# A change to a kernel

A Trainium2 kernel in raw Bass. Each change is traced through the code before it is run; then its result is given, and at the end why.

## The inputs

From the reference program:

~~~python
D_MODEL = 1024
BATCH = 1
SEQ = 1024
DEPTH = 1
MLSTM_HEADS = 4
MLSTM_HEAD_DIM = 256
MLSTM_WIDTH = MLSTM_HEADS * MLSTM_HEAD_DIM
MLSTM_CHUNK = 64
CONV_WIDTH = 4
ATTN_GROUPS = ((128, 1), (512, 4), (2048, 16))
N_GROUPS = len(ATTN_GROUPS)
HEADS_PER_GROUP = 4
ATTN_HEAD_DIM = 128
ATTN_HEADS = N_GROUPS * HEADS_PER_GROUP
ATTN_QKV_WIDTH = ATTN_HEADS * ATTN_HEAD_DIM
ATTN_OUT_WIDTH = HEADS_PER_GROUP * ATTN_HEAD_DIM
ROPE_DIM = ATTN_HEAD_DIM // 4
ROPE_THETA = 500000.0
EPS = 1e-6
IN_SPLITS = (MLSTM_WIDTH, MLSTM_WIDTH, MLSTM_WIDTH, MLSTM_WIDTH, MLSTM_HEADS, MLSTM_HEADS,
             ATTN_QKV_WIDTH, ATTN_QKV_WIDTH, ATTN_QKV_WIDTH, ATTN_OUT_WIDTH, D_MODEL, D_MODEL)
IN_WIDTH = sum(IN_SPLITS)
kernel_name = 'hybrid_mlstm_dilated_attn_block'
_drawn_inputs = setup_inputs
def setup_inputs(seed: int = 0) -> dict:
    key = jax.random.key(seed)
    ks = jax.random.split(key, 20)
    f32 = jnp.float32
    def nrm(k, shape, s):
        return jax.random.normal(k, shape, f32) * s
    x = nrm(ks[0], (BATCH, SEQ, D_MODEL), 1.0)
    c = nrm(ks[1], (BATCH, D_MODEL), 1.0)
    positions = (jax.random.randint(ks[2], (BATCH, 1), 0, 1024) + jnp.arange(SEQ)[None, :]).astype(jnp.int32)
    w_ada = nrm(ks[3], (DEPTH, D_MODEL, 3 * D_MODEL), D_MODEL ** -0.5)
    b_ada = nrm(ks[4], (DEPTH, 3 * D_MODEL), 0.02)
    g_norm = 1.0 + nrm(ks[5], (DEPTH, D_MODEL), 0.02)
    w_in = nrm(ks[6], (DEPTH, D_MODEL, IN_WIDTH), D_MODEL ** -0.5)
    b_igate = nrm(ks[7], (DEPTH, MLSTM_HEADS), 0.1)
    b_fgate = 3.0 + 3.0 * jax.random.uniform(ks[8], (DEPTH, MLSTM_HEADS), f32)
    w_conv = nrm(ks[9], (DEPTH, CONV_WIDTH, MLSTM_WIDTH), CONV_WIDTH ** -0.5)
    b_conv = nrm(ks[10], (DEPTH, MLSTM_WIDTH), 0.02)
    w_q_mlstm = nrm(ks[11], (DEPTH, MLSTM_HEADS, MLSTM_HEAD_DIM, MLSTM_HEAD_DIM), MLSTM_HEAD_DIM ** -0.5)
    w_k_mlstm = nrm(ks[12], (DEPTH, MLSTM_HEADS, MLSTM_HEAD_DIM, MLSTM_HEAD_DIM), MLSTM_HEAD_DIM ** -0.5)
    g_mlstm_head = 1.0 + nrm(ks[13], (DEPTH, MLSTM_HEADS, MLSTM_HEAD_DIM), 0.02)
    skip_mlstm = 1.0 + nrm(ks[14], (DEPTH, MLSTM_WIDTH), 0.02)
    w_out_mlstm = nrm(ks[15], (DEPTH, MLSTM_WIDTH, D_MODEL), MLSTM_WIDTH ** -0.5)
    w_out_attn = nrm(ks[16], (DEPTH, ATTN_OUT_WIDTH, D_MODEL), ATTN_OUT_WIDTH ** -0.5)
    w_out = nrm(ks[17], (DEPTH, D_MODEL, D_MODEL), D_MODEL ** -0.5)
    g_final = 1.0 + nrm(ks[18], (D_MODEL,), 0.02)
    return {'x': x, 'c': c, 'positions': positions, 'w_ada': w_ada, 'b_ada': b_ada,
            'g_norm': g_norm, 'w_in': w_in, 'b_igate': b_igate, 'b_fgate': b_fgate,
            'w_conv': w_conv, 'b_conv': b_conv, 'w_q_mlstm': w_q_mlstm, 'w_k_mlstm': w_k_mlstm,
            'g_mlstm_head': g_mlstm_head, 'skip_mlstm': skip_mlstm, 'w_out_mlstm': w_out_mlstm,
            'w_out_attn': w_out_attn, 'w_out': w_out, 'g_final': g_final}
def setup_inputs(seed=0):
    import zlib
    import numpy as np
    out = dict(_drawn_inputs(seed))
    spreads = {}
    factors = {'g_norm': 3.55,
     'b_igate': 64.0,
     'b_conv': 5.349,
     'g_mlstm_head': 64.0,
     'skip_mlstm': 24.437,
     'g_final': 8.685}
    for name, (base, spread) in spreads.items():
        noise = np.random.default_rng([zlib.crc32(name.encode()), seed]).standard_normal(out[name].shape)
        drawn = base * np.exp(spread * noise) if base else spread * noise
        out[name] = __import__('jax').numpy.asarray(drawn.astype(out[name].dtype))
    for name, factor in factors.items():
        out[name] = (out[name] * factor).astype(out[name].dtype)
    return out
~~~

## The kernel

This version passes the check below. Parts that the changes do not touch are left out, as marked.

~~~python
from contextlib import ExitStack
import numpy as np
import concourse.bass as bass
from concourse import mybir
F32, F32R, I32 = mybir.dt.float32, mybir.dt.float32r, mybir.dt.int32
ACT, ALU, AX = mybir.ActivationFunctionType, mybir.AluOpType, mybir.AxisListType
P = 128
D = 1024
S = 1024
KT = D // P
HALF = 512
HEADS, DH = 4, 256
NCH = S // P
GROUPS = 3
DIL = (1, 4, 16)
ROPE, THETA = 32, 500000.0
EPS = 1e-6
NEG = -1e30
SCALE = 128.0 ** -0.5
KSCALE = DH ** -0.5
# ... lines 21 to 27 stand in the diff
        self.eng, self.sem, self.base, self.per, self.n = eng, sem, turn * per_turn, per_turn, 0
    def __call__(self, ins):
        self.n += 1
        ins.then_inc(self.sem, 1)
        self.eng.wait_ge(self.sem, self.base + self.n)
    def end(self):
        assert not self.per or self.n == self.per, self.n
def order(ap, g, lo=0, n=S):
    return ap[:, lo:lo + n].rearrange("p (u r) -> p r u", r=DIL[g])
def stored(ap, g, lo=0, n=S):
    d = DIL[g]
    return ap.rearrange("p (r u) -> p r u", r=d)[:, :, lo // d:(lo + n) // d]
def build(nc, a, out):
    with ExitStack() as top:
        def sem(name):
            return top.enter_context(nc.semaphore(name))
        def sb(name, shape, dt=F32, ctx=top):
            return ctx.enter_context(nc.sbuf_tensor(name, shape, dt))
        def dram(name, shape):
            return nc.dram_tensor(name, shape, F32, kind="Internal").ap()
        ps = top.enter_context(nc.psum_tensor("banks", [P, 8, HALF], F32))
# ... lines 49 to 57 left out
        ident = sb("ident", [P, P])
# ... lines 59 to 61 left out
        h_hi = sb("h_hi", [P, KT, S], F32R)
# ... lines 63 to 84 left out
        kept = [sem("kept0"), sem("kept1")]
        tile_in = [sem(f"tile_in{k}") for k in range(KT + HEADS)]
        w_split, pool_s, proj = sem("w_split"), sem("pool_split"), sem("proj")
# ... lines 88 to 95 left out
        stages = [setup(nc, a, sem, ps, locals()), mix(nc, a, sem, ps, locals()), merge(nc, a, sem, ps, locals()), finish(nc, a, out, sem, ps, locals())]
# ... lines 97 to 114 left out
        def _(dve):
            for stage in stages:
                stage["vector"](dve)
def buffers(sb, ctx, table):
    return {name: sb(name, shape, dt, ctx) for name, shape, dt in table}
RING = [("wraw", [P, 2, D], F32), ("whi", [P, 2, D], F32R), ("wlo", [P, 2, D], F32R)]
# ... lines 121 to 127 stand in the diff
    ("s_mprev", [HEADS, NCH], F32), ("s_wlast", [HEADS, NCH], F32),
]
STREAM = [
    ("qa", [P, 2, 2, S], F32),
    ("num1", [P, S], F32),
]
MIXING = [
# ... lines 135 to 137 left out
    ("turn", [P, 2, 3 + S], F32),
    ("cv", [P, S], F32), ("sg", [P, S], F32), ("xc", [P, 2, S], F32),
    ("wqk", [P, 2, 2, DH], F32), ("ew", [P, NCH, P], F32), ("dec", [P, NCH], F32),
    ("wqk_lo", [P, 2, 2, DH], F32R),
    ("qm", [P, 2, S], F32), ("km", [P, 2, S], F32),
    ("sw", [P, 2, P], F32), ("kw", [P, 2, DH], F32), ("cst", [P, 2, DH + 1], F32),
    ("hin", [P, DH + 1], F32), ("hnb", [P, DH + 1], F32), ("small", [P, 4], F32), ("vr", [P, 6, NCH], F32),
    ("vt", [P, NCH, P], F32), ("sm", [P, 2, 2, 2 * P], F32), ("pT", [P, 2, 2, P], F32),
    ("nm", [P, 2, 2], F32), ("st", [P, GROUPS, NCH, 2], F32), ("ct", [P, GROUPS, NCH, 2], F32), ("cw", [P, 4, GROUPS, NCH], F32),
    ("cosT", [ROPE, S], F32), ("sinT", [ROPE, S], F32),
]
FINISHING = [
# ... lines 150 to 172 stand in the diff
    def sync(sp):
        def load_ada(j):
            if j >= NADA:
                sp.wait_ge(ada_used, j - NADA + 1)
            src = a["w_ada_cols"][j] if j < 2 * KT else a["w_ada_gate"][(j - 2 * KT) * P:(j - 2 * KT + 1) * P, :]
            sp.dma_start(wada[:, j % NADA, :], src).then_inc(ada_in[j % NADA], 16)
        sp.dma_start(crow[:, 0, :], a["c_row"].broadcast_to([P, D])).then_inc(c_in, 16)
        sp.dma_start(cc[:, 0, :], a["c_cols"]).then_inc(c_in, 16)
        for t in range(NCH):
            sp.dma_start(x_raw[:, t, :], a["x"][t * P:(t + 1) * P, :]).then_inc(tile_in[t], 16)
# ... lines 183 to 186 left out
        T["first_weights"](sp, range(0, 2))
        for j in range(2 * KT, 3 * KT):
            load_ada(j)
            if j == 2 * KT + 2:
                T["first_weights"](sp, range(2, AHEAD))
        sp.wait_ge(ada_used, 3 * KT)
        sp.dma_start(acc_d, acc_g[:]).then_inc(setup_out, 16)
        sp.wait_ge(rows_ready, 4)
        sp.dma_start(rows_d.rearrange("h q s -> h q s"), xnT[0:HEADS, 0:4, :]).then_inc(setup_out, 16)
        sp.dma_start(r1_d, xnT[0:HEADS, 4, :]).then_inc(setup_out, 16)
        sp.dma_start(wi_d, wlast[0:HEADS, :]).then_inc(setup_out, 16)
        sp.wait_ge(setup_out, 64)
    def gpsimd(pool):
        nc.gpsimd.memset(zero[:], 0.0).then_inc(pool_s, 1)
        nc.gpsimd.memset(ident[:], 0.0).then_inc(pool_s, 1)
        nc.gpsimd.memset(band[:], 0.0).then_inc(pool_s, 1)
        nc.gpsimd.memset(diag[:], 0.0).then_inc(pool_s, 1)
        nc.gpsimd.memset(halfpi[:], PI / 2).then_inc(pool_s, 1)
        nc.gpsimd.memset(starts[:], 1.0).then_inc(pool_s, 1)
        nc.gpsimd.memset(mprev[:], 0.0).then_inc(pool_s, 1)
        pool.wait_ge(pool_s, 7)
        nc.gpsimd.affine_select(out=ident[:], in_=ident[:], compare_op=ALU.not_equal, fill=1.0, base=0,
                                pattern=[[-1, P]], channel_multiplier=1).then_inc(consts, 1)
        nc.gpsimd.affine_select(out=band[:, 0:P], in_=band[:, 0:P], compare_op=ALU.is_ge, fill=NEG, base=0,
                                pattern=[[1, P]], channel_multiplier=-1).then_inc(consts, 1)
        nc.gpsimd.affine_select(out=band[:, P:], in_=band[:, P:], compare_op=ALU.is_ge, fill=NEG, base=0,
                                pattern=[[-1, P]], channel_multiplier=1).then_inc(consts, 1)
        nc.gpsimd.affine_select(out=diag[:], in_=diag[:], compare_op=ALU.is_ge, fill=NEG, base=0,
                                pattern=[[-1, P]], channel_multiplier=1).then_inc(consts, 1)
        nc.gpsimd.memset(starts[:, 0::P], 0.0).then_inc(consts, 1)
# ... lines 217 to 249 stand in the diff
        act.dma_start(gb[:], a["gate_bias"]).then_inc(small_in, 16)
        act.dma_start(gw_raw[:], a["w_gates"].rearrange("p (k c) -> p k c", k=KT)).then_inc(gw_in, 16)
        act.wait_ge(c_in, 32)
        A(crow[:, 1, :], crow[:, 0, :], ACT.Sigmoid).then_inc(c_sig, 1)
        A(cc[:, 1, :], cc[:, 0, :], ACT.Sigmoid).then_inc(c_sig, 1)
        act.wait_ge(small_in, 64)
        for t in range(NCH):
            act.wait_ge(tile_in[t], 16)
            if t:
                act.wait_ge(x_sq, t)
            A(sq[:], x_raw[:, t, :], ACT.Square, accum_out=xs[:, 0, t:t + 1]).then_inc(x_sq, 1)
        act.wait_ge(x_var, 1)
        step(A(xs[:, 2, :], xs[:, 1, :], ACT.Ln))
# ... lines 263 to 288 stand in the diff
        dve.wait_ge(c_sig, 2)
        v.tensor_tensor(crow[:, 1, :], crow[:, 0, :], crow[:, 1, :], ALU.mult).then_inc(c_silu, 1)
        v.tensor_tensor(cc[:, 1, :], cc[:, 0, :], cc[:, 1, :], ALU.mult).then_inc(c_silu, 1)
        dve.wait_ge(c_silu, 2)
        dve.wait_ge(small_in, 64)
        def modulation(k):
            for j in (2, 1):
                n = 2 * k + 2 - j
                dve.wait_ge(ada_in[n % NADA], 16 * (n // NADA + 1))
                if n:
                    dve.wait_ge(ada_used, n)
                v.tensor_tensor_reduce(crow[:, 2, :], wada[:, n % NADA, :], crow[:, 1, :], 1.0,
                                       bc[:, (j - 1) * KT + k:(j - 1) * KT + k + 1], ALU.mult, ALU.add, ms[:, j, k:k + 1])\
# ... lines 302 to 316 stand in the diff
        r, w = xs[:, 3, :], xs[:, 4, :]
        step(v.tensor_tensor(w, r, r, ALU.mult))
# ... lines 319 to 335 stand in the diff
            part = wada[:, n % NADA, :]
            dve.wait_ge(ada_in[n % NADA], 16 * (n // NADA + 1))
            if k:
                dve.wait_ge(ada_used, n)
                v.scalar_tensor_tensor(acc_g[:], part, cc[:, 1, k:k + 1], acc_g[:], ALU.mult, ALU.add).then_inc(ada_used, 1)
            else:
                v.tensor_scalar(acc_g[:], part, cc[:, 1, 0:1], None, ALU.mult).then_inc(ada_used, 1)
        row = lambda j: xnT[0:HEADS, j, :]
        by_chunk = lambda j: row(j).rearrange("p (c t) -> p c t", c=NCH)
        dve.wait_ge(gate_abs, 1)
        dve.wait_ge(consts, 6)
        step(v.tensor_scalar(row(7), ps[32:32 + HEADS, 2:4, :], gb[32:32 + HEADS, 1:2], 0.0, ALU.add, ALU.min))
        dve.wait_ge(gate_ls, 1)
        step(v.tensor_tensor(row(7), row(7), row(2), ALU.subtract))
        step(v.tensor_tensor_scan(row(5), starts[:], row(7), 0.0, ALU.mult, ALU.add))
        step(v.tensor_tensor_scan(row(2), row(7), row(0), 0.0, ALU.add, ALU.max))
        step(v.tensor_tensor(row(4), row(5), row(2), ALU.subtract))
        step(v.tensor_copy(mprev[:, 1:NCH], row(2)[:, P - 1:S - P:P]))
        step(v.tensor_tensor(by_chunk(1), by_chunk(4), mprev[:].unsqueeze(2).broadcast_to([HEADS, NCH, P]), ALU.add))
        v.tensor_copy(wlast[:], row(1)[:, P - 1::P]).then_inc(rows_ready, 1)
        v.tensor_scalar(row(2), row(2), -1.0, None, ALU.mult).then_inc(rows_ready, 1)
        v.tensor_tensor(row(0), row(0), row(5), ALU.subtract).then_inc(rows_ready, 1)
        dve.wait_ge(rows_ready, 3)
        v.tensor_tensor(by_chunk(3), by_chunk(0), by_chunk(4)[:, :, P - 1:P].broadcast_to([HEADS, NCH, P]), ALU.add)\
            .then_inc(rows_ready, 1)
        dve.wait_ge(rope_abs, 2)
# ... lines 362 to 380 stand in the diff
                if k == KT - 1:
                    mm.then_inc(g_ready, 1)
    return {"sync": sync, "gpsimd": gpsimd, "tensor": tensor, "scalar": scalar, "vector": vector}
def three_pass(t_, out, w_hi, w_lo, x_hi, x_lo, first, last):
    t_.matmul(out, w_hi, x_hi, start=first, stop=False)
    t_.matmul(out, w_hi, x_lo, start=False, stop=False)
    return t_.matmul(out, w_lo, x_hi, start=False, stop=last)
def mix(nc, a, sem, ps, T):
    ident, zero, band, diag, h_hi, h_lo = (T[n] for n in ("ident", "zero", "band", "diag", "h_hi", "h_lo"))
    rows_d, r1_d, wi_d, stat_d, coef_d, um_d, ua_d = (T[n] for n in ("rows_d", "r1_d", "wi_d", "stat_d", "coef_d", "um_d", "ua_d"))
    w_in, um_out, kept, w_split, pool_s, proj = (T[n] for n in ("w_in", "um_out", "kept", "w_split", "pool_s", "proj"))
    out_used, masked, p_kept, pv_kept, ua_done, ua_out = (T[n] for n in ("out_used", "masked", "p_kept", "pv_kept", "ua_done", "ua_out"))
    wraw, whi, wlo, qa, num1 = (T["kept_on"][n] for n in ("wraw", "whi", "wlo", "qa", "num1"))
    v1, og, hpa, hp, hc, gr, turn, cv, sg, xc, wqk, ew, dec, wqk_lo, qm, km, sw, kw, cst, hin, hnb, small, vr, vt, sm, pT, nm, st, ct, cw, \
        cosT, sinT = T["mixing"].values()
    DVE_STEPS = 68
    xc_hi, xc_lo, wqk_hi = T["xc_hi"], T["xc_lo"], T["wqk_hi"]
    M0, M1, M2, A0, A1, A2 = (ps[:, b, :] for b in range(2, 8))
# ... lines 399 to 406 left out
    e_arg, e_exp, turned, turned_kept, qk_out, qk_kept = (sem(n) for n in ("e_arg", "e_exp", "turned", "turned_kept", "qk_out", "qk_kept"))
    sk_out, sw_done, num_out, inter_kept, num_kept, gated = (sem(n) for n in ("sk_out", "sw_done", "num_out", "inter_kept", "num_kept", "gated"))
    squares, upd_out, state_done, var_done, ln_done, normed = (sem(n) for n in ("squares", "upd_out", "state_done", "var_done", "ln_done", "normed"))
# ... lines 410 to 424 left out
    def sync(sp):
        ahead = a["w_all"][AHEAD:AHEAD + HEADS * MAIN].rearrange("(i n) p c -> i n p c", n=MAIN)
        def weigh_groups(i):
# ... lines 428 to 433 left out
            for g in range(GROUPS):
                sp.dma_start(cb[g], coef_d[g:g + 1, :].broadcast_to([P, S])).then_inc(cb_in[g], 16)
        sp.dma_start(hpa[:], a["head_params"]).then_inc(hp_in, 16)
        for b in range(2):
            sp.sem_inc(um_out[b], 16)
        sp.sem_inc(ua_out, 16)
        with sp.Fori(0, HEADS) as i:
# ... lines 441 to 443 left out
            sp.dma_start(ew[:].rearrange("p c t -> p (c t)"), r1_d[bass.ds(i, 1), :].broadcast_to([P, S])).then_inc(e_in, 16)
# ... lines 445 to 461 left out
    def gpsimd(pool):
        pool.sem_inc(w_split, 2)
        with pool.Fori(0, HEADS) as i:
            for n in range(MAIN):
                raw, hi, lo = wraw[:, n % 2, :], whi[:, n % 2, :], wlo[:, n % 2, :]
                pool.wait_ge(proj, i * 2 * MAIN + 2 * n + 2)
                pool.wait_ge(w_in[n % 2], (i * (MAIN // 2) + n // 2 + 1) * 16)
                nc.gpsimd.tensor_tensor(hi, raw, zero[:].broadcast_to([P, D]), ALU.add).then_inc(pool_s, 1)
                pool.wait_ge(pool_s, i * MAIN + n + 1)
                nc.gpsimd.tensor_tensor(lo, raw, hi.bitcast(F32), ALU.subtract).then_inc(w_split, 1)
                if n == 3:
                    pool.wait_ge(wqk_in, (i + 1) * 16)
                    pool.wait_ge(ua_done, i + 1)
                    flat = lambda w: w[:].rearrange("p j k e -> p (j k e)")
                    nc.gpsimd.tensor_tensor(flat(wqk_hi), flat(wqk), zero[:].broadcast_to([P, D]), ALU.add).then_inc(wqk_split, 1)
                    pool.wait_ge(wqk_split, i * 2 + 1)
                    nc.gpsimd.tensor_tensor(flat(wqk_lo), flat(wqk), flat(wqk_hi).bitcast(F32), ALU.subtract).then_inc(wqk_split, 1)
    def blocks(g, tile):
# ... lines 480 to 486 stand in the diff
                pe.wait_ge(kept[h], i * MAIN + n + 1)
                for k in range(KT):
                    mm = three_pass(t_, ps[:, h, :], whi[:, n % 2, k * P:(k + 1) * P], wlo[:, n % 2, k * P:(k + 1) * P],
                                    h_hi[:, k, h * HALF:(h + 1) * HALF], h_lo[:, k, h * HALF:(h + 1) * HALF],
                                    k == 0, k == KT - 1)
                mm.then_inc(proj, 1)
            def chunk_kept(n):
                for h in range(2):
                    pe.wait_ge(kept[h], i * MAIN + n + 2)
            def turn_chunk(n):
# ... lines 497 to 500 left out
                for j in range(2):
                    m = (n - VA) * 2 + j
                    pe.wait_ge(turned_kept, i * 8 + m + 1)
                    for c in range(4):
                        mm = t_.transpose((A0, A1)[j][:, c * P:(c + 1) * P], tn[n % 2][:, (4 * j + c) * P:(4 * j + c + 1) * P],
                                          ident[:])
                    mm.then_inc(turned, 1)
            def head_qk(js):
# ... lines 509 to 511 left out
                for j in js:
                    pe.wait_ge(qk_kept, i * 8 + j + 1)
                    w, e, h = j // 4, j // 2 % 2, j % 2
                    for d in range(2):
                        tok = slice(h * HALF, (h + 1) * HALF)
                        mm = three_pass(t_, (M0, M1)[h], wqk_hi[:, w, d, e * P:(e + 1) * P], wqk_lo[:, w, d, e * P:(e + 1) * P],
                                        xc_hi[:, d, tok], xc_lo[:, d, tok], d == 0, d == 1)
                    mm.then_inc(qk_out, 1)
            def scores_and_keys(c):
# ... lines 521 to 526 left out
                for d in range(2):
                    mm = t_.transpose(M0[:, P + d * P:P + (d + 1) * P], km[:, d, cs], ident[:])
                mm.then_inc(sk_out, 1)
            def numerator(c):
# ... lines 531 to 534 left out
                for d in range(2):
                    mm = t_.matmul(M2[:, 0:DH + 1], qm[:, d, c * P:(c + 1) * P], cst[:, d, :], start=(d == 0), stop=(d == 1))
                mm.then_inc(num_out, 1)
            def state_update(c):
                pe.wait_ge(num_kept, i * 8 + c + 2)
                for d in range(2):
                    mm = t_.matmul((M1, M2)[d][:, 0:DH + 1], kw[:, c % 2, d * P:(d + 1) * P], v1[:, c, 0:DH + 1],
                                   start=True, stop=True)
                mm.then_inc(upd_out, 1)
            def turn_output():
                pe.wait_ge(normed, i + 2)
                for j in range(4):
                    if j == 3:
                        pe.wait_ge(out_used, i * 4 + 5)
                    for c in range(4):
                        mm = t_.transpose((M0, M1, M2, M0)[j][:, c * P:(c + 1) * P],
                                          og[:, 4 * (j % 2) + c, (j // 2) * P:(j // 2 + 1) * P], ident[:])
                    mm.then_inc(out_turned, 1)
            def turn_values(g):
                chunk_kept(8 + 3 * g)
                pe.wait_ge(turned_kept, i * 8 + 10)
                pe.wait_ge(p_kept, i * 12 + 4 * g + 1)
                pe.wait_ge(pv_kept, i * 12 + 4 * g + 1)
                for j in range(2):
                    for c in range(4):
                        k = 4 * j + c
                        mm = t_.transpose((A1, A2)[j][:, c * P:(c + 1) * P], tn[g % 2][:, k * P:(k + 1) * P], ident[:])
                    mm.then_inc(v_turned, 1)
            def attend(g, x):
                if x == 0:
                    turn_values(g)
                if x < 4:
                    pe.wait_ge(roped, i * 6 + 2 * g + 2)
                    pe.wait_ge(masked, i * 24 + 8 * g + 2 * x + 1)
                    for u in range(2):
                        t, b = 2 * x + u, blocks(g, 2 * x + u)
                        mm = t_.matmul(A0[:, u * 2 * P:u * 2 * P + b * P], qa[:, g % 2, 0, t * P:(t + 1) * P],
                                       qa[:, g % 2, 1, (t + 1 - b) * P:(t + 1) * P], start=True, stop=True)
                    mm.then_inc(score_out, 1)
                if x >= 2:
# ... lines 575 to 577 left out
                    for u in range(2):
                        t, b = 2 * (x - 2) + u, blocks(g, 2 * (x - 2) + u)
                        for j in range(b):
                            mm = t_.matmul(A2[:, u * P:(u + 1) * P], vt[:, t + 1 - b + j, :], pT[:, u, j, :],
                                           start=(j == 0), stop=(j == b - 1))
                    mm.then_inc(pv_out, 1)
                if 1 <= x <= 4:
# ... lines 585 to 587 left out
                    for u in range(2):
                        for j in range(blocks(g, 2 * (x - 1) + u)):
                            mm = t_.transpose(A1[:, (2 * u + j) * P:(2 * u + j + 1) * P],
                                              sm[:, (x - 1) % 2, u, j * P:(j + 1) * P], ident[:])
                    mm.then_inc(p_turned, 1)
            for n in range(MAIN):
# ... lines 594 to 608 left out
                if n == 2:
                    pe.wait_ge(gr_in, (i + 1) * 16)
                    pe.wait_ge(pv_kept, i * 12 + 1)
                    t_.matmul(A2[:, 0:4 * NCH], gr[:], ident[0:4 * NCH, 0:4 * NCH], start=True, stop=True).then_inc(hc_turned, 1)
                if 0 <= c < NCH - 1:
                    state_update(c)
                    scores_and_keys(c + 1)
                if n == 15:
                    turn_output()
                if n >= 9:
# ... lines 619 to 626 stand in the diff
            def keep(n, h):
                act.wait_ge(proj, i * 2 * MAIN + 2 * n + h + 5)
                src, fn = ps[:, h, :], ACT.Copy
                tok = slice(h * HALF, (h + 1) * HALF)
                if n < 2:
                    if n == 1 and h == 0:
                        act.wait_ge(ua_done, i + 1)
                    dst = tn[n][:, tok]
                elif n < QKV:
                    if n < 4 and h == 0:
                        act.wait_ge(conv_done, i * 2 + n - 1)
                    dst, fn = tn[n % 2][:, tok], (ACT.Copy if n < OA else ACT.Sigmoid)
                elif n < ZA:
                    g, j = (n - QKV) // 3, (n - QKV) % 3
                    dst = stored(tn[g % 2] if j == 2 else qa[:, g % 2, j, :], g, h * HALF, HALF)
# ... lines 642 to 652 left out
                A(dst, src, fn).then_inc(kept[h], 1)
            def z_sigmoid(n):
                act.wait_ge(kept[0], i * MAIN + n + 2)
                act.wait_ge(kept[1], i * MAIN + n + 2)
# ... lines 657 to 664 left out
            def xc_high(q):
                act.wait_ge(xc_done, i * 2 + q + 1)
                A(xc_hi[:, q, :], xc[:, q, :], ACT.Copy).then_inc(xc_high_done, 1)
            def head_keep(js):
                for j in js:
                    w, e, h = j // 4, j // 2 % 2, j % 2
                    act.wait_ge(qk_out, i * 8 + j + 1)
                    A((qm, km)[w][:, e, h * HALF:(h + 1) * HALF], (M0, M1)[h], ACT.Copy,
                      scale=KSCALE if w else 1.0).then_inc(qk_kept, 1)
            def intra_weights():
                act.wait_ge(e_arg, i + 1)
                act.wait_ge(hc_turned, i + 1)
                A(hc[:, 0, :], A2[:, 0:NCH], ACT.Copy).then_inc(hc_done, 1)
                A(hc[:, 1:4, :], A2[:, NCH:4 * NCH].rearrange("p (q c) -> p q c", q=3), ACT.Exp).then_inc(hc_done, 1)
                act.wait_ge(dec_in, (i + 1) * 16)
                A(dec[:], dec[:], ACT.Exp).then_inc(hc_done, 1)
# ... lines 681 to 684 left out
            def inter(c):
# ... lines 686 to 689 left out
                A(hin[:], M2[:, 0:DH + 1], ACT.Copy, scale=hc[:, 1, c:c + 1]).then_inc(inter_kept, 1)
                act.wait_ge(gated, i * 8 + c + 1)
                A(hin[:, 0:DH], og[:, c, :], ACT.Square, accum_out=vr[:, 0, c:c + 1]).then_inc(squares, 1)
            def rstd():
                act.wait_ge(var_done, i + 1)
                A(vr[:, 2, :], vr[:, 1, :], ACT.Ln).then_inc(act_s, 1)
                act.wait_ge(act_s, i + 1)
                A(vr[:, 3, :], vr[:, 2, :], ACT.Exp, scale=-0.5).then_inc(ln_done, 1)
            def attend(g, x):
                if x >= 2:
                    s = x - 2
                    act.wait_ge(pv_out, i * 12 + 4 * g + s + 1)
                    A(num[g][:, 2 * P * s:2 * P * (s + 1)], A2[:, 0:2 * P], ACT.Copy).then_inc(pv_kept, 1)
                if x < 4:
                    act.wait_ge(max_done, i * 12 + 4 * g + x + 1)
                    for u in range(2):
                        b = blocks(g, 2 * x + u)
                        A(sm[:, x % 2, u, 0:b * P], sm[:, x % 2, u, 0:b * P], ACT.Exp, bias=nm[:, x % 2, u:u + 1],
                          accum_out=st[:, g, 2 * x + u, 1:2]).then_inc(exp_done, 1)
            for n in range(MAIN):
                c, g = n - 7, (n - 9) // 3
                if n == ZB:
                    act.wait_ge(ct_arg, i + 1)
                    A(cw[:, 1], cw[:, 1], ACT.Exp).then_inc(ct_exp, 1)
# ... lines 714 to 934 left out
def merge(nc, a, sem, ps, T):
    h_hi, h_lo, um_d, ua_d, mg_d, zero = (T[n] for n in ("h_hi", "h_lo", "um_d", "ua_d", "mg_d", "zero"))
    w_in, um_out, kept, tile_in, w_split, pool_s, proj = (T[n] for n in ("w_in", "um_out", "kept", "tile_in", "w_split", "pool_s", "proj"))
# ... lines 938 to 989 left out
    def tensor(pe):
        def product(l, at, j, bank_free, k0, kn, x_hi, x_lo, x_done=None):
            pe.wait_ge(w_split, at + (SPLIT0 + 1))
            for h in range(2):
                bank_free(h)
                for k in range(kn):
                    if x_done is not None and h == 0:
                        pe.wait_ge(x_done, k0 + k + 1)
                    mm = three_pass(nc.tensor, ps[:, 2 * j + h, :], whi[:, l % 2, k * P:(k + 1) * P], wlo[:, l % 2, k * P:(k + 1) * P],
# ... lines 999 to 1001 left out
        def gates(l, at, m):
            for j in range(2):
                def sigmoid_read(h):
                    if isinstance(m, int) and m == 0:
                        if j == 0:
                            pe.wait_ge(kept[h], HEADS * MAIN + 1)
# ... lines 1008 to 1029 left out
    def scalar(act):
        A = nc.scalar.activation
        def sigmoids(m, b, j, at):
            for h in range(2):
                act.wait_ge(proj, 2 * at + (PROJ0 + h + 1))
                A(qa[:, b, j, h * HALF:(h + 1) * HALF], ps[:, 2 * j + h, :], ACT.Sigmoid).then_inc(sig_done, 1)
        def split_high(ks):
            for k in ks:
                act.wait_ge(tile_in[k], 32 if k < KT else 16)
                A(b_hi[:, k, :], b_raw[:, k, :], ACT.Copy).then_inc(b_hi_done, 1)
        act.sem_inc(mg_out, 16)
# ... lines 1041 to 1049 left out
        for k in range(KT):
# ... lines 1051 to 1054 left out
            A(h_hi[:, k, :], raw_lo[:, k, :], ACT.Copy).then_inc(w_hi_done, 1)
        act.wait_ge(merged_half, 4 * KT + 4)
        act.dma_start(mg_d[KT - 1], mg[:]).then_inc(mg_out, 16)
    def vector(dve):
        v = nc.vector
        def merge_tile(m, b, at):
            for h in range(2):
                tok = slice(h * HALF, (h + 1) * HALF)
                sa, sc = qa[:, b, 0, tok], qa[:, b, 1, tok]
                dve.wait_ge(sig_done, 4 * m + 4)
                dve.wait_ge(proj, 2 * at + (PROJ0 + h + 1))
                if h == 0:
                    dve.wait_ge(mg_out, 16 * m + 16)
                v.tensor_tensor(mg[:, tok], sa, ps[:, 4 + h, :], ALU.mult).then_inc(dve_s, 1)
                v.tensor_tensor(sc, sc, ps[:, 6 + h, :], ALU.mult).then_inc(merged_half, 1)
                dve.wait_ge(dve_s, 2 * m + (h + 1))
                dve.wait_ge(merged_half, 4 * m + (2 * h + 5))
                v.tensor_tensor(mg[:, tok], mg[:, tok], sc, ALU.add).then_inc(merged_half, 1)
        def w_out_low(ks):
            for k in ks:
                dve.wait_ge(w_hi_done, k + 1)
                v.tensor_tensor(h_lo[:, k, :], raw_lo[:, k, :], h_hi[:, k, :].bitcast(F32), ALU.subtract).then_inc(w_lo_done, 1)
        dve.sem_inc(merged_half, 4)
        for k in range(KB):
            dve.wait_ge(b_hi_done, k + 1)
            v.tensor_tensor(b_lo[:, k, :], b_raw[:, k, :], b_hi[:, k, :].bitcast(F32), ALU.subtract).then_inc(b_lo_done, 1)
# ... lines 1081 to 1088 left out
def finish(nc, a, out, sem, ps, T):
    mg_d, acc_d, w_hi, w_lo, zero = (T[n] for n in ("mg_d", "acc_d", "h_hi", "h_lo", "zero"))
    w_lo_done, mg_out, merged_half, proj, sig_done = (T[n] for n in ("w_lo_done", "mg_out", "merged_half", "proj", "sig_done"))
    m_hi, m_lo, gate, gf, bg, ones, xt, y, junk, sc = T["finishing"].values()
    mg = T["kept_on"]["num1"]
    mr = T["kept_on"]["qa"][:, 0].rearrange("p b (k c) -> p b k c", k=KT)
    gate_in, ones_set, gate_out = sem("gate_in"), sem("ones_set"), sem("gate_out")
    gate_kept = sem("gate_kept")
    row_in, m_in, x_in = sem("row_in"), [sem("m_in0"), sem("m_in1")], [sem("xr_in0"), sem("xr_in1")]
    m_hi_done, m_split, prod, added = (sem(n) for n in ("m_hi_done", "m_split", "prod", "added"))
    sq_done, ln_done, var_done, y_done, act_s, dve_s = (sem(n) for n in ("sq_done", "lnf_done", "varf_done", "y_done", "act_fin", "dve_fin"))
    y_out = [sem("y_out0"), sem("y_out1")]
    PER = 12
    BRANCH_DONE = 4 + 2 * (HEADS * MAIN + branches_at(KT - 1) + 1)
    def sync(sp):
        for b in range(2):
            sp.sem_inc(y_out[b], 16)
        sp.wait_ge(proj, BRANCH_DONE)
        sp.dma_start(gate[:], acc_d).then_inc(gate_in, 16)
        sp.dma_start(bg[:], a["b_gate"].broadcast_to([P, D])).then_inc(row_in, 16)
# ... lines 1109 to 1115 stand in the diff
    def gpsimd(pool):
        rows = mg_d.rearrange("k p s -> p k s")
        def split(b, ks, m_raw, done):
            nc.gpsimd.tensor_tensor(m_hi[:, b, ks], m_raw, zero[:].unsqueeze(2).broadcast_to([P, ks.stop - ks.start, P]), ALU.add)\
              .then_inc(m_hi_done, 1)
            pool.wait_ge(m_hi_done, done)
            return nc.gpsimd.tensor_tensor(m_lo[:, b, ks], m_raw, m_hi[:, b, ks].bitcast(F32), ALU.subtract)
        pool.wait_ge(mg_out, 16 * KT)
        pool.dma_start(mr[:, 0, 0:KT - 1], rows[:, 0:KT - 1, 0:P]).then_inc(m_in[0], 16)
        pool.wait_ge(proj, BRANCH_DONE)
        nc.gpsimd.memset(ones[:], 1.0).then_inc(ones_set, 1)
        pool.wait_ge(m_in[0], 16)
        split(0, slice(0, KT - 1), mr[:, 0, 0:KT - 1], 1)
        pool.wait_ge(merged_half, 4 * KT + 2)
        split(0, slice(KT - 1, KT), mg[:, 0:P].unsqueeze(1), 2).then_inc(m_split, 1)
# ... lines 1131 to 1133 left out
        split(1, slice(0, KT), mr[:, 1], 3).then_inc(m_split, 1)
        with pool.Fori(1, NCH // 2) as t:
            for b in range(2):
                pool.wait_ge(m_split, t * 2 + (b - 1))
                pool.dma_start(mr[:, b], rows[:, :, bass.ds((t * 2 + b) * P, P)]).then_inc(m_in[b], 16)
                pool.wait_ge(prod, t * 4 + (2 * b - 2))
                pool.wait_ge(m_in[b], t * 16 + 16)
                split(b, slice(0, KT), mr[:, b], t * 2 + (b + 2)).then_inc(m_split, 1)
    def tensor(pe):
        pe.wait_ge(sig_done, 4 * KT)
        pe.wait_ge(gate_in, 16)
        pe.wait_ge(ones_set, 1)
        for h in range(2):
            mm = nc.tensor.matmul(ps[:, 2 + h, :], ones[:], gate[:, h * HALF:(h + 1) * HALF], start=True, stop=True)
        mm.then_inc(gate_out, 1)
        with pe.Fori(0, NCH // 2) as t:
            for b in range(2):
# ... lines 1151 to 1157 stand in the diff
                            pe.wait_ge(w_lo_done, k + 1)
                        cols = slice(h * HALF, (h + 1) * HALF)
                        mm = three_pass(nc.tensor, ps[:, 2 * b + h, :], m_hi[:, b, k, :], m_lo[:, b, k, :], w_hi[:, k, cols],
                                        w_lo[:, k, cols], k == 0, k == KT - 1)
                    mm.then_inc(prod, 1)
    def scalar(act):
        A = nc.scalar.activation
# ... lines 1165 to 1175 stand in the diff
    def vector(dve):
        v = nc.vector
        dve.wait_ge(row_in, 32)
# ... lines 1179 to 1204 stand in the diff
    import concourse.bacc as bacc
    from concourse.bass_utils import run_bass_kernel_spmd
    x = {k: np.asarray(v) for k, v in inputs.items()}
    w_in = x["w_in"][0]
    def tiles(w):
        return np.ascontiguousarray(w.reshape(-1, P, w.shape[1]).transpose(1, 0, 2)).reshape(P, -1)
# ... lines 1211 to 1215 left out
    main = np.empty((HEADS, MAIN, P, D), np.float32)
# ... lines 1217 to 1265 left out
~~~

## The check

Each version is built for the chip and then run in the instruction-level simulator with its race detector on. The run must end, and the outputs must be finite and agree with the reference within bounds. A version can fail by a data race, a semaphore race, a deadlock, NaN or inf, wrong values, a read of memory that it has not written, or a refusal by the build. The simulator fills memory that was never written with NaN and refuses most reads of bytes that still belong to an earlier tile.

## Change 1, to the kernel above

~~~diff
--- before.py
+++ after.py
@@ -21,7 +21,7 @@
 MAIN = 18
 XA, VA, OA, QKV, ZA, ZB = 0, 2, 4, 6, 15, 17
 AHEAD = 4
-NADA = 4
+NADA = 5
 PI = float(np.pi)
 class Steps:
     def __init__(self, eng, sem, turn=0, per_turn=0):
@@ -121,7 +121,7 @@
 SETTING = [
     ("s_xnT", [P, KT, S], F32),
     ("s_gw_raw", [P, KT, P], F32), ("s_gw_hi", [P, KT, P], F32R), ("s_gw_lo", [P, KT, P], F32R), ("s_sq", [P, D], F32),
-    ("s_posi", [ROPE, S], I32), ("s_cc", [P, 3, KT], F32), ("s_crow", [P, 3, D], F32),
+    ("s_cc", [P, 3, KT], F32), ("s_crow", [P, 3, D], F32), ("s_diags", [P, NCH, P], F32),
     ("s_gn", [P, KT], F32), ("s_bc", [P, 2 * KT], F32), ("s_ms", [P, 3, KT], F32), ("s_xs", [P, 6, KT], F32),
     ("s_gb", [P, 2], F32), ("s_rc", [ROPE, 2], F32), ("s_halfpi", [P, 1], F32),
     ("s_angle", [ROPE, 3, S], F32), ("s_acc_g", [P, D], F32), ("s_wada", [P, NADA, D], F32), ("s_starts", [HEADS, S], F32),
@@ -150,23 +150,32 @@
     ("m_hi", [P, 2, KT, P], F32R), ("m_lo", [P, 2, KT, P], F32R),
     ("gate", [P, D], F32), ("gf", [P, D], F32),
     ("bg", [P, D], F32), ("ones", [P, P], F32), ("x_rows", [P, 2, D], F32), ("y", [P, 2, D], F32),
-    ("junk", [P, D], F32), ("row_stats", [P, 2, 6], F32),
+    ("junk", [P, D], F32), ("row_stats", [P, 2, 7], F32),
 ]
 def setup(nc, a, sem, ps, T):
     ident, zero, band, diag = T["ident"], T["zero"], T["band"], T["diag"]
     h_hi, h_lo, x_raw = T["h_hi"], T["h_lo"], T["raw_lo"]
     cosT, sinT = T["mixing"]["cosT"], T["mixing"]["sinT"]
     tile_in, acc_d, rows_d, r1_d, wi_d = T["tile_in"], T["acc_d"], T["rows_d"], T["r1_d"], T["wi_d"]
-    xnT, gw_raw, gw_hi, gw_lo, sq, posi, cc, crow, gn, bc, ms, xs, gb, rc, halfpi, angle, acc_g, wada, starts, mprev, wlast = \
+    xnT, gw_raw, gw_hi, gw_lo, sq, cc, crow, diags, gn, bc, ms, xs, gb, rc, halfpi, angle, acc_g, wada, starts, mprev, wlast = \
         T["setting"].values()
+    posi = angle[:, 1, :].bitcast(I32)
     small_in, c_in, pos_in, gw_in = sem("small_in"), sem("c_in"), sem("pos_in"), sem("gw_in")
     ada_in = [sem(f"ada_in{j}") for j in range(NADA)]
     ada_used, gw_split, consts, rope_s = sem("ada_used"), sem("gw_split"), sem("consts"), sem("rope_steps")
     c_sig, c_silu, x_sq, x_var, x_ln, x_norm, x_turned = \
         (sem(n) for n in ("c_sig", "c_silu", "x_sq", "x_var", "x_ln", "x_norm", "x_turned"))
-    x_kept = [sem("x_kept0"), sem("x_kept1")]
-    ms_ready, h_full, h_high, g_ready = (sem(n) for n in ("ms_ready", "h_full", "h_high", "g_ready"))
-    h_low = [sem("h_low0"), sem("h_low1")]
+    x_kept = sem("x_kept")
+    ms_ready, h_full, g_ready = (sem(n) for n in ("ms_ready", "h_full", "g_ready"))
+    DVE_HIGH, DVE_LOW = (1, 3, 5, 7), (1, 3, 5, 6, 7)
+    h_high = [sem("h_high_act"), sem("h_high_dve")]
+    h_low = [sem("h_low_pool"), sem("h_low_dve")]
+    def high_done(eng, k):
+        on = k in DVE_HIGH
+        eng.wait_ge(h_high[on], sum((j in DVE_HIGH) == on for j in range(k + 1)))
+    def low_done(eng, k):
+        on = k in DVE_LOW
+        eng.wait_ge(h_low[on], sum((j in DVE_LOW) == on for j in range(k + 1)))
     dve_s, act_s, pool_s = sem("dve_setup"), sem("act_setup"), sem("pool_setup")
     rope_arg, rope_abs, gate_abs, gate_ls, rows_ready, setup_out = \
         (sem(n) for n in ("rope_arg", "rope_abs", "gate_abs", "gate_ls", "rows_ready", "setup_out"))
@@ -217,33 +226,19 @@
         pool.wait_ge(consts, 5)
         nc.gpsimd.memset(diag[64:128, 0:64], NEG).then_inc(consts, 1)
         pool.wait_ge(consts, 6)
-        pool.wait_ge(small_in, 64)
-        pool.wait_ge(pos_in, 16)
-        step = Steps(pool, rope_s)
-        g = nc.gpsimd
-        ang, kk, tmp = (angle[:, j, :] for j in range(3))
-        step(g.tensor_copy(tmp, posi[:]))
-        step(g.tensor_scalar(ang, tmp, rc[:, 0:1], None, ALU.mult))
-        step(g.tensor_scalar(kk, ang, 1.0 / (2 * PI), 12582912.0, ALU.mult, ALU.add))
-        step(g.tensor_scalar(kk, kk, 12582912.0, None, ALU.subtract))
-        c1 = 6.28125
-        c2 = float(np.float32(np.round((2 * PI - c1) * 2 ** 19) / 2 ** 19))
-        c3 = float(np.float32(2 * PI - c1 - c2))
-        for c in (c1, c2, c3):
-            step(g.tensor_scalar(tmp, kk, c, None, ALU.mult))
-            step(g.tensor_tensor(ang, ang, tmp, ALU.subtract))
-        g.tensor_scalar(tmp, ang, 3.1415925, -3.1415925, ALU.min, ALU.max).then_inc(rope_arg, 1)
         pool.wait_ge(gw_in, 16)
         nc.gpsimd.tensor_tensor(gw_hi[:], gw_raw[:], zero[:].unsqueeze(2).broadcast_to([P, KT, P]), ALU.add).then_inc(gw_split, 1)
         pool.wait_ge(gw_split, 1)
         nc.gpsimd.tensor_tensor(gw_lo[:], gw_raw[:], gw_hi[:].bitcast(F32), ALU.subtract).then_inc(gw_split, 1)
-        for k in range(0, KT, 2):
-            pool.wait_ge(h_high, k + 1)
+        for k in [k for k in range(KT) if k not in DVE_LOW]:
+            high_done(pool, k)
             nc.gpsimd.tensor_tensor(h_lo[:, k, :], xnT[:, k, :], h_hi[:, k, :].bitcast(F32), ALU.subtract).then_inc(h_low[0], 1)
     def scalar(act):
+        for b in range(2):
+            act.sem_inc(T["kept"][b], 1)
         A = nc.scalar.activation
         step = Steps(act, act_s)
-        act.dma_start(posi[:], a["positions"].partition_broadcast(ROPE)).then_inc(pos_in, 16)
+        act.dma_start(posi, a["positions"].partition_broadcast(ROPE)).then_inc(pos_in, 16)
         act.dma_start(rc[:], a["rope_const"]).then_inc(small_in, 16)
         act.dma_start(gn[:], a["g_cols"]).then_inc(small_in, 16)
         act.dma_start(bc[:], a["b_cols"]).then_inc(small_in, 16)
@@ -263,26 +258,28 @@
         A(xs[:, 3, :], xs[:, 2, :], ACT.Exp, scale=-0.5).then_inc(x_ln, 1)
         for t in range(NCH):
             act.wait_ge(x_turned, t + 1)
-            A(xnT[:, 0:4, t * P:(t + 1) * P], ps[:, 4 + 2 * (t % 2), :].rearrange("p (k c) -> p k c", k=4), ACT.Copy).then_inc(x_kept[0], 1)
-        act.wait_ge(x_kept[0], NCH)
-        act.wait_ge(x_kept[1], NCH)
-        for k in range(KT):
-            act.wait_ge(ms_ready, k + 1)
-            A(xnT[:, k, :], xnT[:, k, :], ACT.Identity, scale=ms[:, 0, k:k + 1], bias=ms[:, 1, k:k + 1]).then_inc(h_full, 1)
-            act.wait_ge(h_full, k + 1)
-            A(h_hi[:, k, :], xnT[:, k, :], ACT.Copy).then_inc(h_high, 1)
-        act.wait_ge(g_ready, 2)
-        act.wait_ge(h_low[0], KT // 2)
-        act.wait_ge(h_low[1], KT // 2)
-        step(A(xnT[0:HEADS, 2, :], ps[32:32 + HEADS, 2:4, :], ACT.Abs, bias=gb[32:32 + HEADS, 1:2]))
-        A(xnT[0:HEADS, 0, :], ps[0:HEADS, 2:4, :], ACT.Identity, bias=gb[0:HEADS, 0:1]).then_inc(gate_abs, 1)
-        step(A(xnT[0:HEADS, 2, :], xnT[0:HEADS, 2, :], ACT.Exp, scale=-1.0))
-        A(xnT[0:HEADS, 2, :], xnT[0:HEADS, 2, :], ACT.Ln, bias=1.0).then_inc(gate_ls, 1)
+            for h in range(2):
+                A(xnT[:, 4 * h:4 * h + 4, t * P:(t + 1) * P], ps[:, 4 + 2 * (t % 2) + h, :].rearrange("p (k c) -> p k c", k=4),
+                  ACT.Copy).then_inc(x_kept, 1)
         act.wait_ge(rope_arg, 1)
         act.wait_ge(consts, 6)
         A(sinT[:], angle[:, 2, :], ACT.Sin).then_inc(rope_abs, 1)
         step(A(angle[:, 1, :], angle[:, 2, :], ACT.Abs))
         A(cosT[:], angle[:, 1, :], ACT.Sin, scale=-1.0, bias=halfpi[0:ROPE, :]).then_inc(rope_abs, 1)
+        act.wait_ge(x_kept, 2 * NCH)
+        for k in range(KT):
+            act.wait_ge(ms_ready, k + 1)
+            A(xnT[:, k, :], xnT[:, k, :], ACT.Identity, scale=ms[:, 0, k:k + 1], bias=ms[:, 1, k:k + 1]).then_inc(h_full, 1)
+            if k not in DVE_HIGH:
+                act.wait_ge(h_full, k + 1)
+                A(h_hi[:, k, :], xnT[:, k, :], ACT.Copy).then_inc(h_high[0], 1)
+        act.wait_ge(g_ready, 2)
+        low_done(act, max(k for k in range(KT) if k not in DVE_LOW))
+        low_done(act, max(DVE_LOW))
+        step(A(xnT[0:HEADS, 2, :], ps[32:32 + HEADS, 2:4, :], ACT.Abs, bias=gb[32:32 + HEADS, 1:2]))
+        A(xnT[0:HEADS, 0, :], ps[0:HEADS, 2:4, :], ACT.Identity, bias=gb[0:HEADS, 0:1]).then_inc(gate_abs, 1)
+        step(A(xnT[0:HEADS, 2, :], xnT[0:HEADS, 2, :], ACT.Exp, scale=-1.0))
+        A(xnT[0:HEADS, 2, :], xnT[0:HEADS, 2, :], ACT.Ln, bias=1.0).then_inc(gate_ls, 1)
     def vector(dve):
         step = Steps(dve, dve_s)
         v = nc.vector
@@ -302,15 +299,26 @@
                     .then_inc(ada_used, 1)
             dve.wait_ge(ada_used, 2 * k + 2)
             v.scalar_tensor_tensor(ms[:, 0, k:k + 1], ms[:, 2, k:k + 1], 1.0, gn[:, k:k + 1], ALU.add, ALU.mult).then_inc(ms_ready, 1)
-        def turned_kept(ts):
-            for t in ts:
-                dve.wait_ge(x_turned, t + 1)
-                v.tensor_copy(xnT[:, 4:8, t * P:(t + 1) * P], ps[:, 5 + 2 * (t % 2), :].rearrange("p (k c) -> p k c", k=4))\
-                    .then_inc(x_kept[1], 1)
+        def high(k):
+            dve.wait_ge(h_full, k + 1)
+            v.tensor_copy(h_hi[:, k, :], xnT[:, k, :]).then_inc(h_high[1], 1)
         def low(k):
-            dve.wait_ge(h_high, k + 1)
+            high_done(dve, k)
             v.tensor_tensor(h_lo[:, k, :], xnT[:, k, :], h_hi[:, k, :].bitcast(F32), ALU.subtract).then_inc(h_low[1], 1)
+        dve.wait_ge(pos_in, 16)
+        ang, kk, tmp = (angle[:, j, :] for j in range(3))
+        step(v.tensor_copy(tmp, posi))
+        step(v.tensor_scalar(ang, tmp, rc[:, 0:1], None, ALU.mult))
+        step(v.tensor_scalar(kk, ang, 1.0 / (2 * PI), 12582912.0, ALU.mult, ALU.add))
+        step(v.tensor_scalar(kk, kk, 12582912.0, None, ALU.subtract))
+        c1 = 6.28125
+        c2 = float(np.float32(np.round((2 * PI - c1) * 2 ** 19) / 2 ** 19))
+        c3 = float(np.float32(2 * PI - c1 - c2))
+        for c in (c1, c2, c3):
+            step(v.scalar_tensor_tensor(ang, kk, -c, ang, ALU.mult, ALU.add))
+        v.tensor_scalar(tmp, ang, 3.1415925, -3.1415925, ALU.min, ALU.max).then_inc(rope_arg, 1)
         modulation(0)
+        modulation(1)
         dve.wait_ge(x_sq, NCH)
         v.tensor_scalar(xs[:, 1, :], xs[:, 0, :], 1.0 / D, EPS, ALU.mult, ALU.add).then_inc(x_var, 1)
         dve.wait_ge(x_ln, 1)
@@ -319,17 +327,22 @@
         step(v.tensor_tensor(w, w, xs[:, 1, :], ALU.mult))
         step(v.tensor_scalar(w, w, -0.5, 1.5, ALU.mult, ALU.add))
         step(v.tensor_tensor(xs[:, 5, :], r, w, ALU.mult))
+        dve.wait_ge(consts, 1)
+        def diagonal(t):
+            v.tensor_scalar(diags[:, t, :], ident[:], xs[:, 5, t:t + 1], None, ALU.mult).then_inc(x_norm, 1)
         for t in range(NCH):
-            v.tensor_scalar(x_raw[:, t, :], x_raw[:, t, :], xs[:, 5, t:t + 1], None, ALU.mult).then_inc(x_norm, 1)
-        turned_kept(range(0, 2))
-        for k in range(KT):
-            if k:
-                modulation(k)
-            if k < 3:
-                turned_kept(range(2 * k + 2, 2 * k + 4))
-            if k >= 3 and k % 2:
-                low(k - 2)
-        low(KT - 1)
+            diagonal(t)
+        for k in range(2, KT):
+            modulation(k)
+            if k - 2 in DVE_HIGH:
+                high(k - 2)
+            if k >= 3 and k - 3 in DVE_LOW:
+                low(k - 3)
+        for k in (KT - 3, KT - 2, KT - 1):
+            if k in DVE_HIGH and k > KT - 3:
+                high(k)
+            if k in DVE_LOW:
+                low(k)
         dve.wait_ge(ada_used, 2 * KT)
         for k in range(KT):
             n = 2 * KT + k
@@ -362,19 +375,19 @@
         step(v.tensor_scalar(sinT[:], sinT[:], rc[:, 1:2], None, ALU.mult))
     def tensor(pe):
         t_ = nc.tensor
+        pe.sem_inc(T["proj"], 4)
         pe.wait_ge(consts, 1)
         for t in range(NCH):
             pe.wait_ge(x_norm, t + 1)
             if t >= 2:
-                for b in range(2):
-                    pe.wait_ge(x_kept[b], t - 1)
+                pe.wait_ge(x_kept, 2 * t - 2)
             for d in range(KT):
-                mm = t_.transpose(ps[:, 4 + 2 * (t % 2) + d // 4, (d % 4) * P:(d % 4 + 1) * P], x_raw[:, t, d * P:(d + 1) * P],
-                                  ident[:])
+                mm = t_.matmul(ps[:, 4 + 2 * (t % 2) + d // 4, (d % 4) * P:(d % 4 + 1) * P], x_raw[:, t, d * P:(d + 1) * P],
+                               diags[:, t, :], start=True, stop=True)
             mm.then_inc(x_turned, 1)
         pe.wait_ge(gw_split, 2)
         for k in range(KT):
-            pe.wait_ge(h_low[k % 2], k // 2 + 1)
+            low_done(pe, k)
             for h in range(2):
                 mm = three_pass(t_, ps[:, 2 + h, :], gw_hi[:, k, :], gw_lo[:, k, :], h_hi[:, k, h * HALF:(h + 1) * HALF],
                                 h_lo[:, k, h * HALF:(h + 1) * HALF], k == 0, k == KT - 1)
@@ -480,7 +493,6 @@
         return 2 if (g == 0 and tile > 0) or (g == 1 and tile % 2 == 1) else 1
     def tensor(pe):
         t_ = nc.tensor
-        pe.sem_inc(proj, 4)
         with pe.Fori(0, HEADS) as i:
             def project(n, h):
                 pe.wait_ge(w_split, i * MAIN + n + 3)
@@ -619,8 +631,6 @@
                     attend(g, 2 * (n - 9 - 3 * g) + 1)
     def scalar(act):
         A = nc.scalar.activation
-        for h in range(2):
-            act.sem_inc(kept[h], 1)
         act.sem_inc(qk_kept, 2)
         act.sem_inc(pv_kept, 1)
         with act.Fori(0, HEADS) as i:
@@ -1109,7 +1119,7 @@
         sp.dma_start(gf[:], a["g_final"].broadcast_to([P, D])).then_inc(row_in, 16)
         with sp.Fori(0, NCH // 2) as t:
             for b in range(2):
-                sp.wait_ge(y_done, t * 2 + b + 1)
+                sp.wait_ge(y_done, t * 4 + 2 * b + 2)
                 sp.dma_start(out[bass.ds((t * 2 + b) * P, P), :], y[:, b, :]).then_inc(y_out[b], 16)
         for b in range(2):
             sp.wait_ge(y_out[b], 16 * (NCH // 2) + 16)
@@ -1151,7 +1161,7 @@
                 pe.wait_ge(m_split, t * 2 + b + 1)
                 if b == 1:
                     pe.wait_ge(gate_kept, 1)
-                pe.wait_ge(added, t * 2 + b + 1)
+                pe.wait_ge(added, t * 4 + 2 * b + 2)
                 for h in range(2):
                     for k in range(KT):
                         if b == 0 and h == 0:
@@ -1165,11 +1175,13 @@
         act.wait_ge(proj, BRANCH_DONE + 2)
         with act.Fori(0, NCH // 2) as t:
             for b in range(2):
-                act.wait_ge(added, t * 2 + b + 1)
+                act.wait_ge(added, t * 4 + 2 * b + 2)
                 act.dma_start(xt[:, b, :], a["x"][bass.ds((t * 2 + b) * P, P), :]).then_inc(x_in[b], 16)
-                act.wait_ge(var_done, t * 4 + 2 * b + 1)
-                A(junk[:], y[:, b, :], ACT.Square, accum_out=sc[:, b, 0:1]).then_inc(sq_done, 1)
-                act.wait_ge(var_done, t * 4 + 2 * b + 2)
+                for h in range(2):
+                    act.wait_ge(added, t * 4 + 2 * b + h + 5)
+                    A(junk[:, h * HALF:(h + 1) * HALF], y[:, b, h * HALF:(h + 1) * HALF], ACT.Square,
+                      accum_out=sc[:, b, 6 * h:6 * h + 1]).then_inc(sq_done, 1)
+                act.wait_ge(var_done, t * 2 + b + 1)
                 A(sc[:, b, 2:3], sc[:, b, 1:2], ACT.Ln).then_inc(act_s, 1)
                 act.wait_ge(act_s, t * 2 + b + 1)
                 A(sc[:, b, 3:4], sc[:, b, 2:3], ACT.Exp, scale=-0.5).then_inc(ln_done, 1)
@@ -1179,26 +1191,31 @@
         dve.wait_ge(gate_out, 1)
         v.tensor_tensor(gate[:], bg[:], ps[:, 2:4, :].rearrange("p h c -> p (h c)"), ALU.add).then_inc(gate_kept, 1)
         dve.wait_ge(gate_kept, 1)
-        dve.sem_inc(added, 2)
+        dve.sem_inc(added, 4)
         with dve.Fori(0, NCH // 2) as t:
             step = Steps(dve, dve_s, t, PER)
             for b in range(2):
-                dve.wait_ge(prod, t * 4 + 2 * b + 2)
-                dve.wait_ge(y_out[b], (t + 1) * 16)
-                step(v.tensor_tensor(y[:, b, :], gate[:], ps[:, 2 * b:2 * b + 2, :].rearrange("p h c -> p (h c)"), ALU.mult))
-                dve.wait_ge(x_in[b], (t + 1) * 16)
-                step(v.tensor_tensor(y[:, b, :], y[:, b, :], xt[:, b, :], ALU.add))
-                v.tensor_copy(sc[:, b, 5:6], y[:, b, 0:1]).then_inc(var_done, 1)
-                v.tensor_copy(sc[:, b, 4:5], y[:, b, 0:1]).then_inc(added, 1)
-                dve.wait_ge(sq_done, t * 2 + b + 1)
-                v.tensor_scalar(sc[:, b, 1:2], sc[:, b, 0:1], 1.0 / D, EPS, ALU.mult, ALU.add).then_inc(var_done, 1)
+                for h in range(2):
+                    cols = slice(h * HALF, (h + 1) * HALF)
+                    dve.wait_ge(prod, t * 4 + 2 * b + h + 1)
+                    if h == 0:
+                        dve.wait_ge(y_out[b], (t + 1) * 16)
+                    step(v.tensor_tensor(y[:, b, cols], gate[:, cols], ps[:, 2 * b + h, :], ALU.mult))
+                    if h == 0:
+                        dve.wait_ge(x_in[b], (t + 1) * 16)
+                    v.tensor_tensor(y[:, b, cols], y[:, b, cols], xt[:, b, cols], ALU.add).then_inc(added, 1)
+                dve.wait_ge(sq_done, t * 4 + 2 * b + 2)
+                step(v.tensor_tensor(sc[:, b, 4:5], sc[:, b, 0:1], sc[:, b, 6:7], ALU.add))
+                v.tensor_scalar(sc[:, b, 1:2], sc[:, b, 4:5], 1.0 / D, EPS, ALU.mult, ALU.add).then_inc(var_done, 1)
                 dve.wait_ge(ln_done, t * 2 + b + 1)
                 r, w = sc[:, b, 3:4], sc[:, b, 4:5]
                 step(v.scalar_tensor_tensor(w, r, sc[:, b, 1:2], r, ALU.mult, ALU.mult))
                 step(v.tensor_scalar(w, w, -0.5, 1.5, ALU.mult, ALU.add))
                 step(v.tensor_tensor(sc[:, b, 5:6], r, w, ALU.mult))
-                step(v.tensor_scalar(y[:, b, :], y[:, b, :], sc[:, b, 5:6], None, ALU.mult))
-                v.tensor_tensor(y[:, b, :], y[:, b, :], gf[:], ALU.mult).then_inc(y_done, 1)
+                for h in range(2):
+                    cols = slice(h * HALF, (h + 1) * HALF)
+                    v.scalar_tensor_tensor(y[:, b, cols], y[:, b, cols], sc[:, b, 5:6], gf[:, cols], ALU.mult, ALU.mult)\
+                        .then_inc(y_done, 1)
             step.end()
     return {"sync": sync, "gpsimd": gpsimd, "tensor": tensor, "scalar": scalar, "vector": vector}
 def kernel(**inputs):
~~~

### Trace

**Step 1. Hunks in order.**
- `NADA` 4→5: `wada` slots, `ada_in` count, slot index `n % NADA`.
- `SETTING`: `s_posi` goes, `s_diags` [P, 8, 128] comes; in `FINISHING`, `row_stats` 6→7 columns.
- `setup` head: `posi` becomes a view of `angle[:, 1]`; one `x_kept`; `h_high` and `h_low` become per-engine pairs with helpers.
- Pool: the rope chain leaves; it now computes lows 0, 2, 4.
- ACT: `kept` increment moves to setup, it copies both halves of banks 4–7, the rope sines come earlier, and it makes highs 0, 2, 4, 6.
- DVE: rope chain, diagonals, highs 1, 3, 5, 7, lows 1, 3, 5, 6, 7.
- PE: `proj` increment moves to setup; transposes become matmuls against `diags`.
- `finish`: `added`, `sq_done`, `y_done` counted per half, `var_done` once per tile.

**Step 2. Space.** `posi` frees 4096 bytes per partition, `diags` takes 4096, and the fifth `wada` slot takes 4096: net +4096, plus 8 in `row_stats`. `SETTING` now sums to about 107060 bytes. How it is laid over the other tables is in omitted lines, so the total cannot be formed. This stays open.

**Step 3. wada ring.** `load_ada(5)` waits `ada_used` >= 1, so DVE has consumed slot 0 (n=0). Load 23 waits 19, and use 18 was slot 3, as is 23 % 5. DVE waits `ada_in[n % 5]` >= 16*(n//5+1): n=0 gives 16, n=5 gives 32, n=23 gives 80. Each fits the loads of that slot.

**Step 4. Rope on DVE.** Does `posi` survive until read? Its DMA is awaited by `pos_in` 16, then `step(v.tensor_copy(tmp, posi))` completes before `kk`, the same bytes, is written two steps later. `rc` is covered by the earlier `dve.wait_ge(small_in, 64)`. Each in-place `scalar_tensor_tensor` gives ang - c*kk and is stepped. ACT overwrites `angle[:, 1]` only after `rope_arg`, behind the stepped reads of `kk`. `halfpi` is covered by `consts` 6. Pool's removed waits on `small_in` and `pos_in` guarded only the removed chain. Whether the earlier write of `sinT` and `cosT` meets another tensor depends on omitted placement.

**Step 5. Diagonal matmul.** The output element [m, n] is the sum over k of x[k, m]*diag[k, n] = x[n, m]*r[n], the same as scaling then transposing. All of `diags[:, t]` is written by `diagonal(t)` from `ident` after `consts` 1 and `xs[:, 5]` after a step. Has PE's view of `x_raw` been ordered after its DMA? DMA → `tile_in` → ACT square → `x_sq` 8 → DVE → `x_norm` → PE: yes. `start=True` four times in one bank clears `has_written` bits, not data, as the Trainium skill's PSUM page states; each quarter is a single-matmul group, so nothing is lost.

**Step 6. x_kept.** ACT adds 2 per tile. PE at t=2 waits 2 (tile 0's copies), at t=5 waits 8 (tiles 0–3), at t=7 waits 12 (tiles 0–5). Banks 4,5 and 6,7 alternate, so reader and writer stay in different banks. ACT waits 16 before modulating `xnT`. The rope sines sit between the copies and that wait; DVE raised `rope_arg` before any wait on `x_sq`, so there is no cycle.

**Step 7. Highs and lows.** DVE's loop gives high 1 at k=3, low 1 at k=4, high 3 at k=5, low 3 at k=6, high 5 at k=7; the tail gives low 5, low 6, high 7, low 7. Both orders ascend, so the counts name the right tiles. Low 6 waits `h_high[0]` >= 4 (ACT's 0, 2, 4, 6). Pool waits 1, 2, 3. PE's `low_done` for k=7 asks 5 on DVE's semaphore. Each low waited for its own high, so `h_hi` is ordered too. High k waits `h_full`; ACT's `h_full` k needs `ms_ready` k+1, issued before DVE's high k, so there is no deadlock. `v.tensor_copy` into F32R is a casting copy; the Trainium skill does not say how it rounds, and the low part subtracts whatever was stored.

**Step 8. Gate rows.** ACT overwrites `xnT` rows after `g_ready` 2, Pool low count 3 and DVE low count 5. DVE's high 7 precedes low 7, which waited for it. Every reader is done.

**Step 9. Early proj and kept.** `proj` 4 from PE's start lets Pool run mix splits n=0 (needs 2) and n=1 (needs 4) before PE ends setup. They write only `whi` and `wlo`; n=2 needs 6, a real projection. PE may project n=0 into banks 0 and 1, which printed setup never uses, after its own lows. n=1 needs `kept` 2, from ACT inside mix. Banks 2 and 3 are still read by ACT and DVE in setup; PE's first printed use there is `head_qk`, which waits `qk_kept`, raised by ACT in mix, with `xc` from DVE. Totals stay 4 and 1, so `BRANCH_DONE` and the keep waits hold. What else `first_weights` waits on is not printed.

**Step 10. finish counts.** `added` starts at 4 and gains 2 per tile. PE and the `xt` DMA wait 4t+2b+2: 2, 4, 6, ..., 16 at t=3, b=1, meaning the same buffer's previous tile was added in both halves. ACT waits 5 and 6 first and 19, 20 last, matching increments 4t+2b+h+1 on top of 4. `prod` rises per half: 1, 2 first, 16 last. DVE reading bank 2b while PE fills 2b+1 uses separate banks. Do steps match `PER = 12`? Per tile: two multiplies, one sum, three Newton steps, 6*2 = 12.

**Step 11. finish buffers.** Column 6 of `sc` exists. Column 4 is stepped before column 1 reads it; its rewrite as `w` follows `ln_done`, which follows `var_done`. The final `y` writes follow `ln_done`, hence both squares. `y_done` 4t+2b+2 means both halves are scaled. Reusing `y[:, b]` waits `y_out[b]`, 16 then 32. The `junk` halves are disjoint, and the next tile's write follows a `var_done` wait that covers both squares.

**Step 12. Weighing.** No printed line yields a fault. The riskiest new access is PE reading `x_raw` unscaled with `diags`, closed by `pe.wait_ge(x_norm, t + 1)`. The remaining risk is unseen placement: 4096 extra bytes, shifted setup buffers and the earlier sines. The forecast is a pass.

Verdict before the run: it passes the check (chance of passing: 80 in 100).

### Result

The version passed the check.

## Why change 1 passed

A near version deadlocked:

~~~text
DeadlockException: Deadlock detected!
simulate(): machine quiescent with 13 timeline(s) still parked — deadlock:
  Core 0: ACT waits for PE, PE waits for DVE, DVE waits for ACT.
  The program has branches, so an instruction said to be still to come may never run.
  Core 0: ACT is stuck at I-3796 (Activation, kernel.py:261): x_turned (Sem153) is 6 and must be >= 7. PE I-1092 (Matmult, kernel.py:389) would add 1, but comes 8 instructions after I-1084, where PE is stuck; 1 more instruction would add to it.
[cut]
~~~

From that version to this one (the hunks that bear on the fault; 3 others are left out):

~~~diff
--- before.py
+++ after.py
@@ -122,5 +122,5 @@
     ("s_xnT", [P, KT, S], F32),
     ("s_gw_raw", [P, KT, P], F32), ("s_gw_hi", [P, KT, P], F32R), ("s_gw_lo", [P, KT, P], F32R), ("s_sq", [P, D], F32),
-    ("s_posi", [ROPE, S], I32), ("s_cc", [P, 3, KT], F32), ("s_crow", [P, 3, D], F32), ("s_diags", [P, 2, P], F32),
+    ("s_cc", [P, 3, KT], F32), ("s_crow", [P, 3, D], F32), ("s_diags", [P, NCH, P], F32),
     ("s_gn", [P, KT], F32), ("s_bc", [P, 2 * KT], F32), ("s_ms", [P, 3, KT], F32), ("s_xs", [P, 6, KT], F32),
     ("s_gb", [P, 2], F32), ("s_rc", [ROPE, 2], F32), ("s_halfpi", [P, 1], F32),
@@ -329,14 +330,9 @@
         dve.wait_ge(consts, 1)
         def diagonal(t):
-            if t >= 2:
-                dve.wait_ge(x_turned, t - 1)
-            v.tensor_scalar(diags[:, t % 2, :], ident[:], xs[:, 5, t:t + 1], None, ALU.mult).then_inc(x_norm, 1)
-        for t in range(2):
+            v.tensor_scalar(diags[:, t, :], ident[:], xs[:, 5, t:t + 1], None, ALU.mult).then_inc(x_norm, 1)
+        for t in range(NCH):
             diagonal(t)
         for k in range(2, KT):
             modulation(k)
-            if k < 5:
-                for t in range(2 * k - 2, 2 * k):
-                    diagonal(t)
             if k - 2 in DVE_HIGH:
                 high(k - 2)
@@ -388,5 +384,5 @@
             for d in range(KT):
                 mm = t_.matmul(ps[:, 4 + 2 * (t % 2) + d // 4, (d % 4) * P:(d % 4 + 1) * P], x_raw[:, t, d * P:(d + 1) * P],
-                               diags[:, t % 2, :], start=True, stop=True)
+                               diags[:, t, :], start=True, stop=True)
             mm.then_inc(x_turned, 1)
         pe.wait_ge(gw_split, 2)
~~~

The fragile spot is the cycle of DVE, PE and ACT around `x_norm`. DVE's `high(1)` waits for `h_full` 2. ACT raises `h_full` only after `act.wait_ge(x_kept, 2 * NCH)`, thus after all eight `x_turned`. PE needs `x_norm` 8 for the last tile. So every `diagonal(t)` must come before the first `high` in DVE's program. Here `for t in range(NCH): diagonal(t)` does this, and the eight slots of `s_diags` remove the need to wait for a free one.

The near version had two slots. It issued diagonals 0 and 1 first, 2 and 3 at k=2, and 4 and 5 at k=3, then `high(1)`, still at k=3. Diagonals 6 and 7 stood at k=4. The message fits: ACT has `x_turned` 6 and wants 7, and PE stands 8 instructions before the increment, thus just ahead of the eight matmuls of tile 6, waiting for DVE. DVE's own entry is cut off, but the message says that DVE waits for ACT, and `h_full` in `high(1)` is the only wait on ACT between diagonals 5 and 6 in DVE's printed code. The rule is the order of the code: an engine cannot reach an increment placed behind a wait that depends on it.

On a chip. No chip run of this version is shown, and a pass in the simulator leaves that open.

The trace in hindsight. The forecast was right. Step 7 came nearest: it closed with "ACT's `h_full` k needs `ms_ready` k+1, issued before DVE's high k, so there is no deadlock". That leaves out ACT's `x_kept` 16 wait and hence all eight `x_norm` increments; what closes it is the full diagonal loop before k=2. Step 6 found the 16 but tested only `rope_arg` for a cycle, and step 12 named the `x_raw` read as the riskiest access instead. The pass settles, for this checker, the space and placement doubts of steps 2 and 4 and the `first_weights` doubt of step 9, which rested on left-out lines, and the F32R copy of step 7.

To carry over. When work moves to an engine that also feeds a pipeline, list that engine's waits in program order and check that every increment those waits depend on, through the other engines, is issued before them, up to the last tile.
